# A change to a kernel

A Trainium2 kernel in raw Bass. Each change is traced through the code before it is run; then its result is given, and at the end why.

## The inputs

From the reference program:

~~~python
D_MODEL = 1024
BATCH = 1
SEQ = 1024
DEPTH = 2
CTX_LEN = 256
GRID_W = 64
GMLP_HEADS = 4
GMLP_HEAD_DIM = 64
GMLP_CHUNK = 128
W_A = GMLP_HEADS * GMLP_HEAD_DIM
DIFF_HEADS = 4
DIFF_HEAD_DIM = 64
DIFF_V_DIM = 2 * DIFF_HEAD_DIM
W_B = DIFF_HEADS * DIFF_V_DIM
CONV_GROUPS = 4
CONV_GROUP_DIM = 64
CONV_WIDTH = 3
W_C = CONV_GROUPS * CONV_GROUP_DIM
D_MIX = W_A + W_B + W_C
D_IN = 3 * W_A + 4 * W_B + 4 * W_C
KV_START = 3 * W_A + W_B
KV_END = KV_START + 2 * W_B
Q_BLOCK = 128
ROPE_BASE = 10000.0
ROPE_PAIRS = DIFF_HEAD_DIM // 4
EPS = 1e-6
kernel_name = "hybrid_parallel_heads_dit_trunk"
_drawn_inputs = setup_inputs
def setup_inputs(seed: int = 0) -> dict:
    key = jax.random.key(seed)
    ks = jax.random.split(key, 24)
    f32 = jnp.float32
    nrm = lambda k, shape, s: jax.random.normal(k, shape, f32) * s
    return {
        "x": nrm(ks[0], (BATCH, SEQ, D_MODEL), 1.0),
        "c": nrm(ks[1], (BATCH, D_MODEL), 1.0),
        "ctx": nrm(ks[2], (BATCH, CTX_LEN, D_MODEL), 1.0),
        "c_ctx": nrm(ks[3], (D_MODEL,), 1.0),
        "w_mod": nrm(ks[4], (DEPTH, D_MODEL, 3 * D_MODEL), 0.5 * D_MODEL ** -0.5),
        "b_mod": nrm(ks[5], (DEPTH, 3 * D_MODEL), 0.02),
        "norm_g": 1.0 + nrm(ks[6], (DEPTH, D_MODEL), 0.02),
        "w_in": nrm(ks[7], (DEPTH, D_MODEL, D_IN), D_MODEL ** -0.5),
        "w_out": nrm(ks[8], (DEPTH, D_MIX, D_MODEL), D_MIX ** -0.5),
        "sgu_norm_g": 1.0 + nrm(ks[9], (DEPTH, W_A), 0.02),
        "sgu_w": nrm(ks[10], (DEPTH, GMLP_HEADS, GMLP_CHUNK, GMLP_CHUNK), GMLP_CHUNK ** -0.5),
        "sgu_b": 1.0 + nrm(ks[11], (DEPTH, GMLP_HEADS, GMLP_CHUNK), 0.02),
        "lambda_q1": nrm(ks[12], (DEPTH, DIFF_HEAD_DIM), 0.1),
        "lambda_k1": nrm(ks[13], (DEPTH, DIFF_HEAD_DIM), 0.1),
        "lambda_q2": nrm(ks[14], (DEPTH, DIFF_HEAD_DIM), 0.1),
        "lambda_k2": nrm(ks[15], (DEPTH, DIFF_HEAD_DIM), 0.1),
        "subln_g": 1.0 + nrm(ks[16], (DEPTH, DIFF_V_DIM), 0.02),
        "conv_w": nrm(ks[17], (DEPTH, CONV_WIDTH, W_C), CONV_WIDTH ** -0.5),
        "conv_b": nrm(ks[18], (DEPTH, W_C), 0.02),
        "final_g": 1.0 + nrm(ks[19], (D_MODEL,), 0.02),
    }
def setup_inputs(seed=0):
    import zlib
    import numpy as np
    out = dict(_drawn_inputs(seed))
    spreads = {}
    factors = {'ctx': 2.97,
     'norm_g': 6.203,
     'sgu_norm_g': 64.0,
     'sgu_b': 64.0,
     'lambda_q1': 7.455,
     'lambda_k1': 5.764,
     'lambda_q2': 6.372,
     'lambda_k2': 8.0,
     'subln_g': 64.0,
     'conv_b': 63.278,
     'final_g': 8.046}
    for name, (base, spread) in spreads.items():
        noise = np.random.default_rng([zlib.crc32(name.encode()), seed]).standard_normal(out[name].shape)
        drawn = base * np.exp(spread * noise) if base else spread * noise
        out[name] = __import__('jax').numpy.asarray(drawn.astype(out[name].dtype))
    for name, factor in factors.items():
        out[name] = (out[name] * factor).astype(out[name].dtype)
    return out
~~~

## The kernel

This version passes the check below. Parts that the changes do not touch are left out, as marked.

~~~python
import math
from contextlib import ExitStack
import numpy as np
import concourse.bass as bass
from concourse import mybir
F32 = mybir.dt.float32
F32R = mybir.dt.float32r
ACT = mybir.ActivationFunctionType
ALU = mybir.AluOpType
AX = mybir.AxisListType
P = 128
D = 1024
KT = D // P
DEPTH = 2
CTX_TILES = 2
LAT_TILES = 8
TILES = CTX_TILES + LAT_TILES
ROWS = TILES * P
D_IN = 3840
GRID_W = 64
HEADS = 4
HD = 64
EPS = 1e-6
GW = 512
COL_U, COL_AZ, COL_Q, COL_K, COL_V, COL_BZ, COL_CB, COL_CX = 0, 512, 768, 1280, 1792, 2304, 2816, 3328
GROUPS = [(COL_U, 512), (COL_AZ, 256), (COL_CB, 512), (COL_CX, 512), (COL_BZ, 512),
          (COL_Q, 512), (COL_K, 512), (COL_V, 512), (0, 512), (512, 512)]
G_UV, G_AZ, G_CBC, G_CXZ, G_BZ, G_Q, G_K, G_V, G_O0, G_O1 = range(10)
NG = len(GROUPS)
NORM_BANKS = [(0, 7), (5, 6, 7)]
NORM_CHUNKS = [(0, 2), (2, 6), (6, 10)]
SC = 1.0 / math.sqrt(HD)
V_BSH, V_BSC, V_G, V_SUB, V_CW, V_CB, V_SB, V_ROWS = 0, 8, 16, 24, 25, 31, 33, 37
def q_tiles(l):
    return list(range(TILES)) if l < DEPTH - 1 else list(range(CTX_TILES, TILES))
def row_chunks(l):
    c = [(0, 256, 0, 256), (256, 512, 1, 0), (768, 512, 2, 0)]
    return c if l < DEPTH - 1 else c[1:]
def lam_init(l):
    return 0.8 - 0.6 * math.exp(-0.3 * l)
def q_turns(l):
    return [(0, 4), (4, 8), (8, 10)] if l < DEPTH - 1 else [(2, 6), (6, 10)]
Y_ORDER = (0, 1, 2, 3, 4, 6, 7, 5)
WM_COLS, WM_SLOTS = 1024, 8
WM_TILES = KT * 3 * D // WM_COLS
K_TURNS = [(0, 4), (4, 8), (8, 10)]
LOW_KEYS = 6
PREP_BANKS = (0, 1, 2, 6, 7)
def key_turns(t):
    return [(0, 2)] if t < CTX_TILES else [(0, 4), (4, LOW_KEYS), (LOW_KEYS, TILES)]
def chunk_of(t):
    return (0, 2) if t < 2 else ((2, 6) if t < 6 else (6, 10))
def norm_order(l):
    return NORM_CHUNKS if l == 0 else NORM_CHUNKS[1:] + NORM_CHUNKS[:1]
def n_xn_due(l, i):
    return sum(b - a for a, b in norm_order(l)[:i + 1])
def chunk_due(l, n):
    t = q_tiles(l)[n] if n >= 0 else None
    return chunk_of(t) if t is not None and chunk_of(t)[1] == t + 1 else None
def prep_turns(l):
    return [(i, m, r0, r1) for i, turns in enumerate((q_turns(l), K_TURNS)) for m in range(2) for r0, r1 in turns]
# ... lines 62 to 77 left out
def build(nc, x, c, ctx_in, c_ctx, w_mod, b_mod, norm_g, w_in, w_out, sgu_g, sgu_w, sgu_b,
          lq1, lk1, lq2, lk2, subln_g, conv_w, conv_b, final_g, cos_t, sin_t, out,
          x1_d, yT_d, bz_d, gate_d):
    with ExitStack() as st:
        def sb(name, shape, dt=F32):
            return st.enter_context(nc.sbuf_tensor(name, shape, dt))
        def sem(name):
            return st.enter_context(nc.semaphore(name))
        H = sb("H", [P, 2 * KT * ROWS], F32R)
        QX = sb("QX", [P, TILES * 3 * GW])
        with nc.sbuf_tensor("WM", [P, WM_SLOTS, WM_COLS], F32) as WM:
            pass
        W = sb("W", [P, 2, KT, GW], F32R)
        RAW = sb("RAW", [P, 4 * ROWS])
        SM = sb("SM", [P, ROWS + LAT_TILES * P])
# ... lines 93 to 99 left out
        stat = sb("stat", [P, 3, TILES])
        lamE = sb("lamE", [P, DEPTH, 4])
        nlam = sb("nlam", [P, DEPTH])
        gsub = sb("gsub", [P, DEPTH])
        nmax = sb("nmax", [P, 2, 2])
        Z = sb("Z", [P, 2, 2])
        rz = sb("rz", [P, 4, 2])
        ez = sb("ez", [P, TILES])
        PS = st.enter_context(nc.psum_tensor("PS", [P, 8, 512], F32))
        PF = PS[:, :, :].rearrange("p b n -> p (b n)")
        Hs = H[:, :].rearrange("p (s k n) -> p s k n", s=2, k=KT)
        X = QX[:, 0:TILES * D].rearrange("p (r d) -> p r d", d=D)
        XT = TILES * D
# ... lines 113 to 130 left out
        def head_cols(h, off):
            return slice(off, off + P) if h is None else bass.ds(h * P + off, P)
        def swapped(h, i):
            if i == 0 and h is not None:
                return qkv[:, CTX_TILES:TILES, bass.ds(h * P + GW, P)]
            return SM[:, ROWS * i:ROWS * i + LAT_TILES * P].rearrange("p (r n) -> p r n", n=P)
        def y_rows(k, t0):
            at = P * (k - 2) if 2 <= k < 6 else GW + P * (k % 4)
            return qkv[:, t0:TILES, at:at + P]
# ... lines 140 to 144 left out
        mod_turned, mod_cols = sem("mod_turned"), sem("mod_cols")
# ... lines 146 to 157 left out
            "y_out", "bzh_in", "o_full", "o_z",
            "o_x"]
        once = [
            "f_sq", "f_ms", "f_root", "f_rstd", "f_y", "f_out", "fg_in", "x_out"]
        common = {n: sem(n) for n in shared + once}
        common["x_in"] = [sem(f"x_in{i}") for i in range(3)]
        common["y_in"] = [sem(f"y_in{i}") for i in range(4)]
        S = [{**common, **{n: sem(f"L{l}_{n}") for n in own}} for l in range(DEPTH)]
        def unit_base(l):
            nq = len(q_tiles(l))
            base, n = [], 0
            for units in (nq, nq, 4, 4, 4, nq, TILES, TILES):
                base.append(n)
                n += units
            return base + [n]
        def group_end(l, g):
            if g >= G_O0:
                return S[l]["o_full"], len(q_tiles(l)) * (g - G_O0 + 1)
            return S[l]["p_full"], unit_base(l)[g + 1]
        block = st.enter_context(nc.Block())
        @block.sync
        def _(sp):
# ... lines 180 to 192 left out
            def load_gate_bias(l):
                sp.dma_start(gate_row[l], b_mod[l, 2 * D:3 * D].partition_broadcast(2)).then_inc(bgate_in[l], 16)
# ... lines 195 to 219 left out
            def load_group(l, g):
                n = NG * l + g
                sp.wait_ge(w_lo, KT * n)
                col, w = GROUPS[g]
                src = (w_out if g >= G_O0 else w_in)[l, :, col:col + w]
                sp.dma_start(wraw[:, :, 0:w], src.rearrange("(k p) n -> p k n", p=P)).then_inc(w_raw, 16)
            for l in range(DEPTH):
# ... lines 227 to 255 left out
                def load_bz(h):
                    sp.wait_ge(s["v_lo"], h + (1 + 4 * l))
                    sp.dma_start(qkv[:, ts[0]:TILES, bass.ds(h * P + 2 * GW, P)],
                                 bz_d[bass.ds(h, 1), :, lo_row:ROWS].rearrange("o p (r n) -> p (o r) n", n=P)).then_inc(s["bzh_in"], 16)
                with sp.Fori(0, HEADS - 1) as h:
                    load_bz(h)
# ... lines 262 to 265 left out
                for i, k in enumerate((0, 1, 6, 7)):
                    sp.dma_start(y_rows(k, ts[0]), yT_d[i, :, lo_row:ROWS].rearrange("p (r n) -> p r n", n=P)).then_inc(s["y_in"][i], 16)
                sp.wait_ge(s["yb_ready"], HEADS)
                sp.wait_ge(gate_out, 32)
# ... lines 270 to 272 left out
                if l == 0:
                    sp.dma_start(X[:, 0:2, :], ctx_in[0].rearrange("(r p) d -> p r d", p=P)).then_inc(s["x_in"][0], 16)
                else:
                    sp.wait_ge(S[0]["x_out"], 16 * TILES)
                for i, (a, b) in enumerate(NORM_CHUNKS[1:]):
                    src = xv[:, a - 2:b - 2, :] if l == 0 else x1_d[a:b].rearrange("r p d -> p r d")
                    sp.dma_start(X[:, a:b, :], src).then_inc(s["x_in"][i + 1], 16)
                load_group(l, G_O1)
                if l == 0:
                    load_group(l + 1, G_UV)
                    for n, r in enumerate(ts):
                        sp.wait_ge(s["o_x"], nq + n + 1)
                        sp.dma_start(x1_d[r], X[:, r, :]).then_inc(s["x_out"], 16)
                else:
                    sp.dma_start(QX[:, XT + 1024:XT + 2048], final_g.partition_broadcast(P)).then_inc(s["fg_in"], 16)
                    for n, r in enumerate(ts):
                        sp.wait_ge(s["f_y"], n + 1)
                        sp.dma_start(out[0, P * n:P * (n + 1), :], X[:, r, :]).then_inc(s["f_out"], 16)
                    sp.wait_ge(s["f_out"], 16 * nq)
        @block.gpsimd
        def _(pool):
            nc.gpsimd.memset(ident[:, :], 0.0).then_inc(ident_ready, 1)
            pool.wait_ge(ident_ready, 1)
            nc.gpsimd.affine_select(out=ident[:, :], in_=ident[:, :], compare_op=ALU.not_equal, fill=1.0,
                                    base=0, pattern=[[-1, P]], channel_multiplier=1).then_inc(ident_ready, 1)
            nc.gpsimd.memset(ones[:, :], 1.0 / P).then_inc(ident_ready, 1)
            pool.wait_ge(tab_in, 32)
            for l in range(DEPTH):
# ... lines 301 to 305 left out
                def swap_halves(h, off, i):
                    src = qkv[:, CTX_TILES:TILES, head_cols(h, off + GW * i)].rearrange("p r (a f e) -> p r a f e", f=2, e=16)
                    dst = swapped(h, i).rearrange("p r (a f e) -> p r a f e", f=2, e=16)
                    tab = sinT[:, :, :].rearrange("p r (a f e) -> p r a f e", f=2, e=16)
                    for m in range(2):
                        for f in range(2):
                            nc.gpsimd.tensor_tensor(dst[:, :, 2 * m:2 * m + 2, f, :], src[:, :, 2 * m:2 * m + 2, 1 - f, :],
                                                    tab[:, :, :, f, :], ALU.mult).then_inc(s["rope_swap"], 1)
                swap_halves(None, 0, 0)
                swap_halves(None, 0, 1)
                def head(h, last):
                    full = 0
                    for n in range(nq):
                        if n + n0 >= CTX_TILES:
                            b = n % 2
                            pool.wait_ge(s["coef"], h * nq + (n + 1))
                            e0, e1 = prob[:, b, 0, P * LOW_KEYS:], prob[:, b, 1, P * LOW_KEYS:]
                            nc.gpsimd.tensor_tensor(e1, e1, rz[:, 3, b:b + 1].to_broadcast([P, ROWS - P * LOW_KEYS]), ALU.mult).then_inc(s["comb_mul"], 1)
                            pool.wait_ge(s["comb_mul"], h * LAT_TILES + (full + 1))
                            nc.gpsimd.tensor_tensor(e0, e0, e1, ALU.add).then_inc(s["comb"], 1)
                            full += 1
                        if n == 0:
# ... lines 328 to 338 left out
                    pool.wait_ge(s["sq_done"], h * (3 - l) + (3 - l))
                    nc.gpsimd.tensor_tensor(y, y, SM[:, P * n0:ROWS].rearrange("p (r n) -> p r n", n=P), ALU.mult).then_inc(s["yb_ready"], 1)
                with pool.Fori(0, HEADS - 1) as h:
                    head(h, False)
                head(HEADS - 1, True)
        @block.tensor
        def _(pe):
# ... lines 346 to 352 left out
            def mod_tile(j):
                k, c = j % WM_TILES // 3, j % 3
                pe.wait_ge(wm_in[j % WM_SLOTS], 16 * (j // WM_SLOTS + 1))
                for b in range(2):
                    t = mm(PS[0:2, 1 + 2 * c + b, :], condT[:, :, k], WM[:, j % WM_SLOTS, 512 * b:512 * (b + 1)],
                           start=(k == 0), stop=(k == KT - 1))
                t.then_inc(wm_used, 1)
            def mod_turn(l):
                pe.wait_ge(mod_rows, 4 * (l + 1))
                for n in range(16):
                    t = nc.tensor.transpose(PS[:, 7, 2 * n:2 * n + 2], mod_row[:, P * n:P * (n + 1)], ident[0:2, 0:2])
                t.then_inc(mod_turned, 1)
# ... lines 365 to 369 left out
            def three(o, wt, mv, start, stop):
                mm(o, wt(0), mv(0), start=start, stop=False)
                mm(o, wt(0), mv(1), start=False, stop=False)
                return mm(o, wt(1), mv(0), start=False, stop=stop)
            def rows_unit(bank, r, w, wait_n, last_of_group):
                for k in range(KT):
                    if wait_n is not None:
                        pe.wait_ge(w_lo, wait_n + k + 1)
                    t = three(PS[:, bank, 0:w], lambda i: Hs[:, i, k, P * r:P * (r + 1)],
                              lambda i: W[:, i, k, 0:w], k == 0, k == KT - 1)
                    if last_of_group and k < KT - 1:
                        t.then_inc(w_used, 1)
                return t
            def cols_unit(bank, ct, l, wait_n, last_of_group):
                for k in range(KT):
                    if wait_n is not None:
                        pe.wait_ge(w_lo, wait_n + k + 1)
                    for r0, n, b, o in row_chunks(l):
                        t = three(PS[:, bank + b, o:o + n], lambda i: W[:, i, k, P * ct:P * (ct + 1)],
                                  lambda i: Hs[:, i, k, r0:r0 + n], k == 0, k == KT - 1)
                    if last_of_group and k < KT - 1:
                        t.then_inc(w_used, 1)
                return t
            for l in range(DEPTH):
# ... lines 394 to 398 left out
                if l == 0:
                    pe.wait_ge(mod_cols, 3)
                def norm_turn(n):
                    (a, b), k = order[n]
                    if k == 0:
                        pe.wait_ge(s["n_xn"], 10 * l + n_xn_due(l, n // KT))
                    if n >= len(banks):
                        pe.wait_ge(s["n_h"], n - len(banks) + 1 + 24 * l)
                    for r in range(a, b):
                        t = nc.tensor.transpose(PS[:, banks[n % len(banks)], P * (r - a):P * (r - a + 1)],
                                                X[:, r, P * k:P * (k + 1)], ident[:, :])
                    t.then_inc(s["n_turned"], 1)
# ... lines 411 to 419 left out
                for g in (G_UV, G_AZ):
                    for n, r in enumerate(ts):
                        u = ub[g] + n
                        for i in range(3):
                            if turns:
                                norm_turn(turns.pop(0))
                        if u >= 5:
                            pe.wait_ge(s["p_free"], u - 4)
                        if g == G_UV:
                            pe.wait_ge(s["n_lo"], 24 * l + KT * (norm_order(l).index(chunk_of(r)) + 1))
                        t = rows_unit(u % 5, r, GROUPS[g][1], KT * (NG * l + g) if n == 0 else None, n == nq - 1)
                        t.then_inc(s["p_full"], 1)
                        if (l, g, n) == (0, G_UV, 0):
                            mod_turn(1)
                if l == 0:
                    pe.wait_ge(mod_cols, 6)
                    pe.wait_ge(gate_rows, 4)
                pe.wait_ge(s["p_free"], ub[G_CBC])
# ... lines 438 to 492 left out
                def slot(h):
                    _, bank, back = plan[used[0]]
                    pe.wait_ge(s["slot_free"], h * nslot + (nprep + used[0] - back + 1))
                    used[0] += 1
                    return bank
# ... lines 498 to 516 left out
                    def scores(n, m):
                        if n:
                            pe.wait_ge(s[f"exp{m}"], h * nq + n)
                        tile = ts[n]
                        for r0, w in (((0, 256),) if tile < CTX_TILES else ((0, 512), (512, 512), (1024, 256))):
                            o = 1536 * m + r0
                            for part in range(2):
                                t = mm(PF[:, o:o + w], qst[:, m, P * tile:P * (tile + 1)],
                                       kst[:, part, m, r0:r0 + w], start=(part == 0), stop=(part == 1))
                        t.then_inc(s[f"s_full{m}"], 1)
                    def turn(n, k0, k1):
                        b = slot(h)
                        for kk in range(k0, k1):
                            t = nc.tensor.transpose(PS[:, b, P * (kk - k0):P * (kk - k0 + 1)],
                                                    prob[:, n % 2, 0, P * kk:P * (kk + 1)], ident[:, :])
                        t.then_inc(s["slot_full"], 1)
                    def values(chunk):
                        a, e = chunk
                        w = P * (e - a)
                        nk = CTX_TILES if a < CTX_TILES else TILES
                        pe.wait_ge(s["slot_free"], h * nslot + (nprep + used[0]))
                        pe.wait_ge(s["v_lo"], h + (1 + 4 * l))
                        b = slot(h)
                        for kk in range(nk):
                            t = three(PS[:, b, 0:w], lambda i: vhl[:, i, kk, :], lambda i: aT[:, i, kk, 0:w],
                                      kk == 0, kk == nk - 1)
                        t.then_inc(s["slot_full"], 1)
# ... lines 544 to 592 left out
        def _(act):
            A = nc.scalar.activation
            act.wait_ge(setup_turned, 1)
            A(condT[:, :, :], PS[:, 0, 128:144].rearrange("p (j k) -> p j k", j=2), ACT.Silu).then_inc(cond_ready, 1)
            act.wait_ge(lam_dve, 2 * DEPTH)
            for l in range(DEPTH):
                A(lamE[:, l, 2:4], lamE[:, l, 0:2], ACT.Exp).then_inc(lam_exp, 1)
            def norm_stats(l):
                s, done = S[l], 0
                for i, (a, b) in enumerate(norm_order(l)):
                    if l == 0:
                        act.wait_ge(s["x_in"][i], 16)
                    for r in range(a, b):
                        if l:
                            act.wait_ge(S[l - 1]["o_x"], len(q_tiles(l - 1)) + r + 1)
                        if done:
                            act.wait_ge(s["n_sq"], done + 10 * l)
                        A(QX[:, XT:XT + D], X[:, r, :], ACT.Square, accum_out=stat[:, 0, r:r + 1]).then_inc(s["n_sq"], 1)
                        done += 1
                    act.wait_ge(s["n_ms"], i + 1 + 3 * l)
                    A(stat[:, 1, a:b], stat[:, 1, a:b], ACT.Sqrt).then_inc(s["n_root"], 1)
            def copy_mod_rows(l):
                act.wait_ge(wm_used, WM_TILES * (l + 1))
                if l:
                    act.wait_ge(mod_turned, l)
                for b in range(4):
                    A(mod_row[:, 512 * b:512 * (b + 1)], PS[0:2, 1 + b, :], ACT.Copy).then_inc(mod_rows, 1)
            def split_hi(l, g):
                n = NG * l + g
                w = GROUPS[g][1]
                act.wait_ge(w_raw, 16 * (n + 1))
                for k in range(KT):
                    if n and k < KT - 1:
                        act.wait_ge(w_used, (KT - 1) * (n - 1) + k + 1)
                    elif n:
                        act.wait_ge(*group_end(*divmod(n - 1, NG)))
                    A(W[:, 0, k, 0:w], wraw[:, k, 0:w], ACT.Copy).then_inc(w_hi, 1)
            norm_stats(0)
            copy_mod_rows(0)
            for l in range(DEPTH):
                s = S[l]
                ts = q_tiles(l)
                nq, ub = len(ts), unit_base(l)
                lo = ts[0] * P
                if l:
                    norm_stats(l)
                else:
                    act.wait_ge(mod_cols, 3)
                for n, ((a, b), k) in enumerate([(c, k) for c in norm_order(l) for k in range(KT)]):
                    j = 1 if a < CTX_TILES else 0
                    w = P * (b - a)
# ... lines 644 to 652 left out
                for n, r in enumerate(ts):
# ... lines 654 to 658 left out
                    if n:
                        act.wait_ge(s["sg_sq"], n)
                    A(QX[:, 7680:7936], uv[:, r, 256:512], ACT.Square, accum_out=stat[:, 2, r:r + 1]).then_inc(s["sg_sq"], 1)
                act.wait_ge(s["sg_ms"], 1 + 1 * l)
                A(stat[:, 0, ts[0]:], stat[:, 0, ts[0]:], ACT.Sqrt).then_inc(s["sg_root"], 1)
# ... lines 664 to 728 left out
                def ctx_rows(h, off):
                    for i in range(2):
                        src = qkv[:, 0:CTX_TILES, head_cols(h, off + GW * (i if l == 0 else 1))]
                        for m in range(2):
                            t = A(rope[:, i, 0:CTX_TILES, P * m:P * (m + 1)].rearrange("p r (d n) -> p r d n", d=2),
                                  src[:, :, HD * m:HD * (m + 1)].unsqueeze(2).to_broadcast([P, CTX_TILES, 2, HD]), ACT.Copy)
                        t.then_inc(s["ctx_qk"], 1)
                def split_y(i):
                    k = Y_ORDER[i]
                    if k in (0, 1, 6, 7):
                        act.wait_ge(s["y_in"][(0, 1, 6, 7).index(k)], 16 + 16 * l)
                    else:
                        act.wait_ge(s["yb_ready"], k - 1)
                    A(Hs[:, 0, k, lo:].rearrange("p (r n) -> p r n", n=P), y_rows(k, ts[0]), ACT.Copy).then_inc(s["y_hi"], 1)
                def prep(full, at):
                    for n, (i, m, r0, r1) in enumerate(prep_turns(l)):
                        act.wait_ge(s["slot_full"], full + (at + n + 1))
                        src = PS[:, PREP_BANKS[n % 5], 0:P * (r1 - r0)]
                        if i == 0:
                            A(qst[:, m, P * r0:P * r1], src, ACT.Copy, scale=SC).then_inc(s["slot_hi"], 1)
                        else:
                            A(kst[:, 0, m, P * r0:P * r1], src, ACT.Copy).then_inc(s["slot_hi"], 1)
# ... lines 751 to 753 left out
                def head(h, last):
                    n = nprep
                    def exps(q, m):
                        w = 256 if ts[q] < CTX_TILES else ROWS
                        act.wait_ge(s[f"max{m}"], h * nq + (q + 1))
                        A(prob[:, q % 2, m, 0:w], PF[:, 1536 * m:1536 * m + w], ACT.Exp,
                          bias=nmax[:, m, q % 2:q % 2 + 1], accum_out=Z[:, m, q % 2:q % 2 + 1]).then_inc(s[f"exp{m}"], 1)
                    def turned_hi(q, k0, k1, n):
                        c0 = (ts[q] - chunk_of(ts[q])[0]) * P
                        act.wait_ge(s["slot_full"], h * nslot + (n + 1))
                        A(aT[:, 0, k0:k1, c0:c0 + P], PS[:, 6 + (n - nprep) % 2, 0:P * (k1 - k0)].rearrange("p (k q) -> p k q", q=P),
                          ACT.Copy).then_inc(s["slot_hi"], 1)
                    def squares(chunk, n):
                        w = P * (chunk[1] - chunk[0])
                        act.wait_ge(s["slot_full"], h * nslot + (n + 1))
                        A(SM[:, P * chunk[0]:P * chunk[1]], PS[:, 6 + (n - nprep) % 2, 0:w], ACT.Square).then_inc(s["slot_hi"], 1)
# ... lines 770 to 802 left out
                    act.wait_ge(s["ms_full"], h + 1)
                    A(r, PF[:, 1536 + lo:1536 + ROWS], ACT.Ln).then_inc(s["ln_done"], 1)
                    act.wait_ge(s["ln_done"], h + 2)
                    A(r, r, ACT.Exp, scale=-0.5).then_inc(s["rstd_done"], 1)
# ... lines 807 to 809 left out
                split_y(7)
                split_hi(l, G_O1)
                if l < DEPTH - 1:
                    split_hi(l + 1, G_UV)
                else:
                    for n, r in enumerate(ts):
                        act.wait_ge(s["o_x"], nq + n + 1)
                        if n:
                            act.wait_ge(s["f_sq"], n)
                        A(QX[:, XT + 2048:XT + 3072], X[:, r, :], ACT.Square, accum_out=stat[:, 0, r:r + 1]).then_inc(s["f_sq"], 1)
                        act.wait_ge(s["f_ms"], n + 1)
                        A(stat[:, 1, r:r + 1], stat[:, 1, r:r + 1], ACT.Sqrt).then_inc(s["f_root"], 1)
        @block.vector
        def _(dve):
            V = nc.vector
            dve.wait_ge(vec_in, 16 * 22)
            for l in range(DEPTH):
                lv = SM[:, 256 * l:256 * (l + 1)].rearrange("p (a b n) -> p a b n", a=2, b=2)
                o = SM[:, 512 + P * l:512 + P * (l + 1)].rearrange("p (a n) -> p a n", a=2)
                V.tensor_tensor(o, lv[:, :, 0, :], lv[:, :, 1, :], ALU.mult).then_inc(lam_dve, 1)
                dve.wait_ge(lam_dve, 2 * l + 1)
                V.reduce_sum(lamE[:, l, 0:2], o, AX.X).then_inc(lam_dve, 1)
# ... lines 832 to 838 left out
            dve.wait_ge(setup_cols, 1)
            for l in range(DEPTH):
                V.tensor_scalar(gsub[:, l:l + 1], vc[:, l, V_SUB:V_SUB + 1], 1.0 - lam_init(l), None, ALU.mult).then_inc(setup_cols, 1)
            def norm_scale(l):
                s, done = S[l], 0
                for i, (a, b) in enumerate(norm_order(l)):
                    dve.wait_ge(s["n_sq"], n_xn_due(l, i) + 10 * l)
                    V.tensor_scalar(stat[:, 1, a:b], stat[:, 0, a:b], 1.0 / D, EPS, ALU.mult, ALU.add).then_inc(s["n_ms"], 1)
                    dve.wait_ge(s["n_root"], i + 1 + 3 * l)
                    V.reciprocal(stat[:, 1, a:b], stat[:, 1, a:b]).then_inc(s["n_rstd"], 1)
                    dve.wait_ge(s["n_rstd"], i + 1 + 3 * l)
                    if l:
                        dve.wait_ge(S[l - 1]["x_out"], 16 * TILES)
                    for r in range(a, b):
                        V.tensor_scalar(X[:, r, :], X[:, r, :], stat[:, 1, r:r + 1], None, ALU.mult).then_inc(s["n_xn"], 1)
            def add_gates(l):
                dve.wait_ge(bgate_in[l], 16)
                dve.wait_ge(wm_used, WM_TILES * (l + 1))
                for b in range(2):
                    g = gate_row[l][:, 512 * b:512 * (b + 1)]
                    V.tensor_tensor(g, PS[0:2, 5 + b, :], g, ALU.add).then_inc(gate_rows, 1)
            def mod_columns(l):
                dve.wait_ge(mod_turned, l + 1)
                for part in range(2):
                    V.tensor_tensor(shA[:, l, part, :, :], PS[:, 7, 16 * part:16 * part + 16].rearrange("p (k j) -> p j k", j=2),
                                    vc[:, l, 8 * part:8 * part + 8].unsqueeze(1).to_broadcast([P, 2, KT]), ALU.add).then_inc(mod_cols, 1)
                dve.wait_ge(mod_cols, 3 * l + 2)
                V.scalar_tensor_tensor(out=shA[:, l, 1, :, :], in0=shA[:, l, 1, :, :], scalar=1.0,
                                       in1=vc[:, l, V_G:V_G + 8].unsqueeze(1).to_broadcast([P, 2, KT]),
                                       op0=ALU.add, op1=ALU.mult).then_inc(mod_cols, 1)
            def split_lo(l, g):
                n = NG * l + g
                w = GROUPS[g][1]
                for k in range(KT):
                    dve.wait_ge(w_hi, KT * n + k + 1)
                    V.tensor_tensor(W[:, 1, k, 0:w], wraw[:, k, 0:w], W[:, 0, k, 0:w].bitcast(F32), ALU.subtract).then_inc(w_lo, 1)
            norm_scale(0)
            add_gates(0)
            mod_columns(0)
            for l in range(DEPTH):
                s = S[l]
                ts = q_tiles(l)
                nq, ub = len(ts), unit_base(l)
                lo = ts[0] * P
                if l:
                    norm_scale(l)
                for n, ((a, b), k) in enumerate([(c, k) for c in norm_order(l) for k in range(KT)]):
                    ht = QX[:, XT + 1024 + 512 * (n % 4):XT + 1024 + 512 * (n % 4) + P * (b - a)]
                    dve.wait_ge(s["n_h"], n + 1 + 24 * l)
                    V.tensor_copy(Hs[:, 0, k, P * a:P * b], ht).then_inc(s["n_hi"], 1)
                    dve.wait_ge(s["n_hi"], n + 1 + 24 * l)
# ... lines 890 to 895 left out
                dve.wait_ge(s["sg_sq"], nq)
                V.tensor_scalar(stat[:, 0, ts[0]:], stat[:, 2, ts[0]:], 1.0 / 256, EPS, ALU.mult, ALU.add).then_inc(s["sg_ms"], 1)
                dve.wait_ge(s["sg_root"], 1 + 1 * l)
                V.reciprocal(stat[:, 0, ts[0]:], stat[:, 0, ts[0]:]).then_inc(s["sg_rstd"], 1)
                dve.wait_ge(s["sg_rstd"], 1 + 1 * l)
                dve.wait_ge(s["sg_in"], 32 + 32 * l)
                for r in ts:
                    V.scalar_tensor_tensor(out=uv[:, r, 256:512], in0=uv[:, r, 256:512], scalar=stat[:, 0, r:r + 1],
                                           in1=sguG[:, :], op0=ALU.mult, op1=ALU.mult).then_inc(s["sg_v"], 1)
                split_lo(l, G_CBC)
                half = nq // 2
# ... lines 907 to 955 left out
                def rope_muls(h, off):
                    for i in range(2):
                        dve.wait_ge(s["rope_swap"], 4 * (i + 1) + 32 * l if h is None else h * 8 + (8 + 4 * (i + 1) + 32 * l))
                        x = qkv[:, CTX_TILES:TILES, head_cols(h, off + GW * i)].rearrange("p r (m n) -> p r m n", m=2)
                        V.tensor_tensor(x, x, cosT[:, :, :].unsqueeze(2).to_broadcast([P, LAT_TILES, 2, HD]), ALU.mult).then_inc(s["rope_mul"], 1)
                def rope_adds(h, off):
                    for i in range(2):
                        dve.wait_ge(s["rope_mul"], i + 1 + 8 * l if h is None else h * 2 + (i + 3 + 8 * l))
                        x = qkv[:, CTX_TILES:TILES, head_cols(h, off + GW * i)]
                        for m in range(2):
                            dst = rope[:, i, CTX_TILES:TILES, P * m:P * (m + 1)].rearrange("p r (d n) -> p r d n", d=2)
                            c, w = [a[:, :, HD * m:HD * (m + 1)].unsqueeze(2).to_broadcast([P, LAT_TILES, 2, HD])
                                    for a in (x, swapped(h, i))]
                            t = V.tensor_tensor(dst, c, w, ALU.add)
                        t.then_inc(s["rope_ready"], 1)
                def prep_lo(full, at):
                    for n, (i, m, r0, r1) in enumerate(prep_turns(l)):
                        dve.wait_ge(s["slot_hi"], full + (at + n + 1))
                        src = PS[HD * (1 - i):P, PREP_BANKS[n % 5], 0:P * (r1 - r0)]
                        if i == 0:
                            q = qst[HD:P, m, P * r0:P * r1]
                            V.scalar_tensor_tensor(out=q, in0=src, scalar=SC, in1=q.bitcast(F32),
                                                   op0=ALU.mult, op1=ALU.subtract).then_inc(s["slot_free"], 1)
                        else:
                            V.tensor_tensor(kst[:, 1, m, P * r0:P * r1], src,
                                            kst[:, 0, m, P * r0:P * r1].bitcast(F32), ALU.subtract).then_inc(s["slot_free"], 1)
# ... lines 982 to 984 left out
                def head(h, last):
                    n = nprep
                    def maxima(q, m):
                        w = 256 if ts[q] < CTX_TILES else ROWS
                        dve.wait_ge(s[f"s_full{m}"], h * nq + (q + 1))
                        V.tensor_reduce(nmax[:, m, q % 2:q % 2 + 1], PF[:, 1536 * m:1536 * m + w], AX.X, ALU.max,
                                        negate=True).then_inc(s[f"max{m}"], 1)
                    def combine(q):
                        b = q % 2
                        w = 256 if ts[q] < CTX_TILES else P * LOW_KEYS
                        z0, z1 = Z[:, 0, b:b + 1], Z[:, 1, b:b + 1]
                        at = h * nq + (q + 1)
                        dve.wait_ge(s["exp0"], at)
                        V.tensor_scalar(rz[:, 1, b:b + 1], z0, nlam[:, l:l + 1], None, ALU.mult)
                        V.scalar_tensor_tensor(out=ez[:, ts[q]:ts[q] + 1], in0=z0, scalar=EPS * P, in1=z0, op0=ALU.mult, op1=ALU.mult)
                        dve.wait_ge(s["exp1"], at)
                        V.reciprocal(rz[:, 0, b:b + 1], z1).then_inc(s["rz_done"], 1)
                        dve.wait_ge(s["rz_done"], at)
                        V.tensor_tensor(rz[:, 3, b:b + 1], rz[:, 1, b:b + 1], rz[:, 0, b:b + 1], ALU.mult).then_inc(s["coef"], 1)
                        e0, e1 = prob[:, b, 0, 0:w], prob[:, b, 1, 0:w]
                        dve.wait_ge(s["coef"], at)
                        V.scalar_tensor_tensor(out=e0, in0=e1, scalar=rz[:, 3, b:b + 1], in1=e0,
                                               op0=ALU.mult, op1=ALU.add).then_inc(s["comb_low"], 1)
                    def turned_lo(q, k0, k1, n):
                        c0 = (ts[q] - chunk_of(ts[q])[0]) * P
                        dve.wait_ge(s["slot_hi"], h * nslot + (n + 1))
                        V.tensor_tensor(aT[:, 1, k0:k1, c0:c0 + P],
                                        PS[:, 6 + (n - nprep) % 2, 0:P * (k1 - k0)].rearrange("p (k q) -> p k q", q=P),
                                        aT[:, 0, k0:k1, c0:c0 + P].bitcast(F32), ALU.subtract).then_inc(s["slot_free"], 1)
                    def outputs(chunk, n):
# ... lines 1015 to 1017 left out
                        V.scalar_tensor_tensor(out=qkv[:, a:e, bass.ds(h * P, P)],
                                               in0=PS[:, 6 + (n - nprep) % 2, 0:P * (e - a)].rearrange("p (r n) -> p r n", n=P),
                                               scalar=gsub[:, l:l + 1], in1=qkv[:, a:e, bass.ds(h * P + 2 * GW, P)],
                                               op0=ALU.mult, op1=ALU.mult).then_inc(s["slot_free"], 1)
                        for r in range(a, e):
                            sq = SM[:, P * r:P * (r + 1)]
# ... lines 1024 to 1057 left out
                def y_low(i):
                    k = Y_ORDER[i]
                    dve.wait_ge(s["y_hi"], i + 1 + 8 * l)
                    y = Hs[:, :, k, lo:].rearrange("p s (r n) -> p s r n", n=P)
                    V.tensor_tensor(y[:, 1, :, :], y_rows(k, ts[0]), y[:, 0, :, :].bitcast(F32), ALU.subtract).then_inc(s["y_lo"], 1)
# ... lines 1063 to 1065 left out
                dve.wait_ge(s["rstd_done"], HEADS)
                V.tensor_tensor(y, y, SM[:, lo:ROWS].rearrange("p (r n) -> p r n", n=P), ALU.mult).then_inc(s["yb_ready"], 1)
                y_low(KT - 1)
                dve.wait_ge(s["gate_in"], 32 + 32 * l)
                dve.wait_ge(s["y_lo"], KT + 8 * l)
                for g in range(2):
                    for n, r in enumerate(ts):
                        if g == 0 and n == nq - 1:
                            split_lo(l, G_O1)
                        if g == 1 and n == nq - 1 and l < DEPTH - 1:
                            split_lo(l + 1, G_UV)
                        u = nq * g + n
                        z = QX[:, XT + 4096 + 512 * (u % 2):XT + 4608 + 512 * (u % 2)]
                        j = 1 if r < CTX_TILES else 0
                        dve.wait_ge(s["o_full"], u + 1)
                        if u >= 2:
                            dve.wait_ge(s["o_x"], u - 1)
                        V.tensor_tensor(z, PS[:, u % 5, :], SM[:, D * j + GW * g:D * j + GW * (g + 1)], ALU.mult).then_inc(s["o_z"], 1)
                        dve.wait_ge(s["o_z"], u + 1)
                        if g == 0:
                            c = NORM_CHUNKS.index(chunk_of(r))
                            dve.wait_ge(s["x_in"][c], 32 + 16 * l)
                        xs = X[:, r, GW * g:GW * (g + 1)]
                        V.tensor_tensor(xs, xs, z, ALU.add).then_inc(s["o_x"], 1)
                        if g == 1 and l == DEPTH - 1:
                            dve.wait_ge(s["f_sq"], n + 1)
                            V.tensor_scalar(stat[:, 1, r:r + 1], stat[:, 0, r:r + 1], 1.0 / D, EPS, ALU.mult, ALU.add).then_inc(s["f_ms"], 1)
                            dve.wait_ge(s["f_root"], n + 1)
                            V.reciprocal(stat[:, 1, r:r + 1], stat[:, 1, r:r + 1]).then_inc(s["f_rstd"], 1)
                            dve.wait_ge(s["f_rstd"], n + 1)
                            dve.wait_ge(s["fg_in"], 16)
                            V.scalar_tensor_tensor(out=X[:, r, :], in0=X[:, r, :], scalar=stat[:, 1, r:r + 1],
                                                   in1=QX[:, XT + 1024:XT + 2048], op0=ALU.mult, op1=ALU.mult).then_inc(s["f_y"], 1)
def rope_tables():
    row = np.repeat(np.arange(LAT_TILES * P // GRID_W), GRID_W).astype(np.float32)
    col = np.tile(np.arange(GRID_W), LAT_TILES * P // GRID_W).astype(np.float32)
    n = HD // 4
    inv = (np.float32(10000.0) ** (-np.arange(n, dtype=np.float32) / np.float32(n))).astype(np.float32)
    cos, sin = [], []
    for pos in (row, col):
        ang = pos[:, None] * inv
        cos += [np.cos(ang), np.cos(ang)]
        sin += [-np.sin(ang), np.sin(ang)]
    lay = lambda a: np.ascontiguousarray(np.concatenate(a, 1).astype(np.float32).reshape(LAT_TILES, P, HD).transpose(1, 0, 2))
    return lay(cos), lay(sin)
_INS = ["x", "c", "ctx", "c_ctx", "w_mod", "b_mod", "norm_g", "w_in", "w_out", "sgu_norm_g", "sgu_w", "sgu_b",
        "lambda_q1", "lambda_k1", "lambda_q2", "lambda_k2", "subln_g", "conv_w", "conv_b", "final_g"]
def kernel(**inputs):
# ... lines 1114 to 1118 left out
    for name, a in [(n, np.ascontiguousarray(inputs[n])) for n in _INS] + [("cos_t", cos), ("sin_t", sin)]:
        arrays[f"in_{name}"] = a
        args.append(nc.dram_tensor(f"in_{name}", a.shape, mybir.dt.from_np(a.dtype), kind="ExternalInput").ap())
    args.append(nc.dram_tensor("out_0", (1, LAT_TILES * P, D), F32, kind="ExternalOutput").ap())
    for name, shape in (("x1_d", (TILES, P, D)), ("yT_d", (4, P, ROWS)), ("bz_d", (HEADS, P, ROWS)),
                        ("gate_d", (DEPTH, 2, D))):
        args.append(nc.dram_tensor(name, shape, F32, kind="Internal").ap())
# ... lines 1126 to 1129 left out
~~~

## The check

Each version is built for the chip and then run in the instruction-level simulator with its race detector on. The run must end, and the outputs must be finite and agree with the reference within bounds. A version can fail by a data race, a semaphore race, a deadlock, NaN or inf, wrong values, a read of memory that it has not written, or a refusal by the build. The simulator fills memory that was never written with NaN and refuses most reads of bytes that still belong to an earlier tile.

## Change 1, to the kernel above

~~~diff
--- before.py
+++ after.py
@@ -103,7 +103,7 @@
         gsub = sb("gsub", [P, DEPTH])
         nmax = sb("nmax", [P, 2, 2])
         Z = sb("Z", [P, 2, 2])
-        rz = sb("rz", [P, 4, 2])
+        rz = sb("rz", [P, 2, 2])
         ez = sb("ez", [P, TILES])
         PS = st.enter_context(nc.psum_tensor("PS", [P, 8, 512], F32))
         PF = PS[:, :, :].rearrange("p b n -> p (b n)")
@@ -158,9 +158,10 @@
             "y_out", "bzh_in", "o_full", "o_z",
             "o_x"]
         once = [
-            "f_sq", "f_ms", "f_root", "f_rstd", "f_y", "f_out", "fg_in", "x_out"]
+            "f_sq", "f_ms", "f_root", "f_rstd", "f_y", "f_out", "fg_in"]
         common = {n: sem(n) for n in shared + once}
         common["x_in"] = [sem(f"x_in{i}") for i in range(3)]
+        common["x_out"] = [sem(f"x_out{i}") for i in range(2)]
         common["y_in"] = [sem(f"y_in{i}") for i in range(4)]
         S = [{**common, **{n: sem(f"L{l}_{n}") for n in own}} for l in range(DEPTH)]
         def unit_base(l):
@@ -273,7 +274,8 @@
                 if l == 0:
                     sp.dma_start(X[:, 0:2, :], ctx_in[0].rearrange("(r p) d -> p r d", p=P)).then_inc(s["x_in"][0], 16)
                 else:
-                    sp.wait_ge(S[0]["x_out"], 16 * TILES)
+                    sp.wait_ge(S[0]["x_out"][0], 16 * 6)
+                    sp.wait_ge(S[0]["x_out"][1], 16 * 4)
                 for i, (a, b) in enumerate(NORM_CHUNKS[1:]):
                     src = xv[:, a - 2:b - 2, :] if l == 0 else x1_d[a:b].rearrange("r p d -> p r d")
                     sp.dma_start(X[:, a:b, :], src).then_inc(s["x_in"][i + 1], 16)
@@ -282,7 +284,7 @@
                     load_group(l + 1, G_UV)
                     for n, r in enumerate(ts):
                         sp.wait_ge(s["o_x"], nq + n + 1)
-                        sp.dma_start(x1_d[r], X[:, r, :]).then_inc(s["x_out"], 16)
+                        sp.dma_start(x1_d[r], X[:, r, :]).then_inc(s["x_out"][r // 6], 16)
                 else:
                     sp.dma_start(QX[:, XT + 1024:XT + 2048], final_g.partition_broadcast(P)).then_inc(s["fg_in"], 16)
                     for n, r in enumerate(ts):
@@ -320,7 +322,7 @@
                             b = n % 2
                             pool.wait_ge(s["coef"], h * nq + (n + 1))
                             e0, e1 = prob[:, b, 0, P * LOW_KEYS:], prob[:, b, 1, P * LOW_KEYS:]
-                            nc.gpsimd.tensor_tensor(e1, e1, rz[:, 3, b:b + 1].to_broadcast([P, ROWS - P * LOW_KEYS]), ALU.mult).then_inc(s["comb_mul"], 1)
+                            nc.gpsimd.tensor_tensor(e1, e1, rz[:, 1, b:b + 1].to_broadcast([P, ROWS - P * LOW_KEYS]), ALU.mult).then_inc(s["comb_mul"], 1)
                             pool.wait_ge(s["comb_mul"], h * LAT_TILES + (full + 1))
                             nc.gpsimd.tensor_tensor(e0, e0, e1, ALU.add).then_inc(s["comb"], 1)
                             full += 1
@@ -421,7 +423,7 @@
                     for n, r in enumerate(ts):
                         u = ub[g] + n
                         for i in range(3):
-                            if turns:
+                            if turns and n:
                                 norm_turn(turns.pop(0))
                         if u >= 5:
                             pe.wait_ge(s["p_free"], u - 4)
@@ -597,20 +599,14 @@
             act.wait_ge(lam_dve, 2 * DEPTH)
             for l in range(DEPTH):
                 A(lamE[:, l, 2:4], lamE[:, l, 0:2], ACT.Exp).then_inc(lam_exp, 1)
-            def norm_stats(l):
-                s, done = S[l], 0
-                for i, (a, b) in enumerate(norm_order(l)):
-                    if l == 0:
-                        act.wait_ge(s["x_in"][i], 16)
-                    for r in range(a, b):
-                        if l:
-                            act.wait_ge(S[l - 1]["o_x"], len(q_tiles(l - 1)) + r + 1)
-                        if done:
-                            act.wait_ge(s["n_sq"], done + 10 * l)
-                        A(QX[:, XT:XT + D], X[:, r, :], ACT.Square, accum_out=stat[:, 0, r:r + 1]).then_inc(s["n_sq"], 1)
-                        done += 1
-                    act.wait_ge(s["n_ms"], i + 1 + 3 * l)
-                    A(stat[:, 1, a:b], stat[:, 1, a:b], ACT.Sqrt).then_inc(s["n_root"], 1)
+            def norm_square(l, r):
+                if r:
+                    act.wait_ge(S[l]["n_sq"], r + 10 * l)
+                A(QX[:, XT:XT + D], X[:, r, :], ACT.Square, accum_out=stat[:, 0, r:r + 1]).then_inc(S[l]["n_sq"], 1)
+            def norm_root(l, i):
+                a, b = norm_order(l)[i]
+                act.wait_ge(S[l]["n_ms"], i + 1 + 3 * l)
+                A(stat[:, 1, a:b], stat[:, 1, a:b], ACT.Sqrt).then_inc(S[l]["n_root"], 1)
             def copy_mod_rows(l):
                 act.wait_ge(wm_used, WM_TILES * (l + 1))
                 if l:
@@ -627,17 +623,18 @@
                     elif n:
                         act.wait_ge(*group_end(*divmod(n - 1, NG)))
                     A(W[:, 0, k, 0:w], wraw[:, k, 0:w], ACT.Copy).then_inc(w_hi, 1)
-            norm_stats(0)
+            for i, (a, b) in enumerate(NORM_CHUNKS):
+                act.wait_ge(S[0]["x_in"][i], 16)
+                for r in range(a, b):
+                    norm_square(0, r)
+                norm_root(0, i)
             copy_mod_rows(0)
             for l in range(DEPTH):
                 s = S[l]
                 ts = q_tiles(l)
                 nq, ub = len(ts), unit_base(l)
                 lo = ts[0] * P
-                if l:
-                    norm_stats(l)
-                else:
-                    act.wait_ge(mod_cols, 3)
+                act.wait_ge(mod_cols, 3 * (l + 1))
                 for n, ((a, b), k) in enumerate([(c, k) for c in norm_order(l) for k in range(KT)]):
                     j = 1 if a < CTX_TILES else 0
                     w = P * (b - a)
@@ -810,7 +807,15 @@
                 split_y(7)
                 split_hi(l, G_O1)
                 if l < DEPTH - 1:
-                    split_hi(l + 1, G_UV)
+                    for n, r in enumerate(ts):
+                        if n == nq - 1:
+                            split_hi(l + 1, G_UV)
+                        act.wait_ge(s["o_x"], nq + n + 1)
+                        norm_square(l + 1, r)
+                        if r + 1 == norm_order(l + 1)[0][1]:
+                            norm_root(l + 1, 0)
+                    norm_root(l + 1, 1)
+                    norm_root(l + 1, 2)
                 else:
                     for n, r in enumerate(ts):
                         act.wait_ge(s["o_x"], nq + n + 1)
@@ -839,18 +844,21 @@
             dve.wait_ge(setup_cols, 1)
             for l in range(DEPTH):
                 V.tensor_scalar(gsub[:, l:l + 1], vc[:, l, V_SUB:V_SUB + 1], 1.0 - lam_init(l), None, ALU.mult).then_inc(setup_cols, 1)
-            def norm_scale(l):
-                s, done = S[l], 0
-                for i, (a, b) in enumerate(norm_order(l)):
-                    dve.wait_ge(s["n_sq"], n_xn_due(l, i) + 10 * l)
-                    V.tensor_scalar(stat[:, 1, a:b], stat[:, 0, a:b], 1.0 / D, EPS, ALU.mult, ALU.add).then_inc(s["n_ms"], 1)
-                    dve.wait_ge(s["n_root"], i + 1 + 3 * l)
-                    V.reciprocal(stat[:, 1, a:b], stat[:, 1, a:b]).then_inc(s["n_rstd"], 1)
-                    dve.wait_ge(s["n_rstd"], i + 1 + 3 * l)
-                    if l:
-                        dve.wait_ge(S[l - 1]["x_out"], 16 * TILES)
-                    for r in range(a, b):
-                        V.tensor_scalar(X[:, r, :], X[:, r, :], stat[:, 1, r:r + 1], None, ALU.mult).then_inc(s["n_xn"], 1)
+            def norm_rstd(l, i):
+                s, (a, b) = S[l], norm_order(l)[i]
+                dve.wait_ge(s["n_sq"], b + 10 * l)
+                V.tensor_scalar(stat[:, 1, a:b], stat[:, 0, a:b], 1.0 / D, EPS, ALU.mult, ALU.add).then_inc(s["n_ms"], 1)
+                dve.wait_ge(s["n_root"], i + 1 + 3 * l)
+                V.reciprocal(stat[:, 1, a:b], stat[:, 1, a:b]).then_inc(s["n_rstd"], 1)
+            def norm_scale(l, i):
+                s, (a, b) = S[l], norm_order(l)[i]
+                dve.wait_ge(s["n_rstd"], i + 1 + 3 * l)
+                if l:
+                    dve.wait_ge(s["x_out"][0], 16 * 6)
+                    if i:
+                        dve.wait_ge(s["x_out"][1], 16 * 4)
+                for r in range(a, b):
+                    V.tensor_scalar(X[:, r, :], X[:, r, :], stat[:, 1, r:r + 1], None, ALU.mult).then_inc(s["n_xn"], 1)
             def add_gates(l):
                 dve.wait_ge(bgate_in[l], 16)
                 dve.wait_ge(wm_used, WM_TILES * (l + 1))
@@ -872,7 +880,9 @@
                 for k in range(KT):
                     dve.wait_ge(w_hi, KT * n + k + 1)
                     V.tensor_tensor(W[:, 1, k, 0:w], wraw[:, k, 0:w], W[:, 0, k, 0:w].bitcast(F32), ALU.subtract).then_inc(w_lo, 1)
-            norm_scale(0)
+            for i in range(len(NORM_CHUNKS)):
+                norm_rstd(0, i)
+                norm_scale(0, i)
             add_gates(0)
             mod_columns(0)
             for l in range(DEPTH):
@@ -881,8 +891,12 @@
                 nq, ub = len(ts), unit_base(l)
                 lo = ts[0] * P
                 if l:
-                    norm_scale(l)
+                    norm_rstd(l, 1)
+                    norm_rstd(l, 2)
                 for n, ((a, b), k) in enumerate([(c, k) for c in norm_order(l) for k in range(KT)]):
+                    if l and n == KT:
+                        norm_scale(l, 1)
+                        norm_scale(l, 2)
                     ht = QX[:, XT + 1024 + 512 * (n % 4):XT + 1024 + 512 * (n % 4) + P * (b - a)]
                     dve.wait_ge(s["n_h"], n + 1 + 24 * l)
                     V.tensor_copy(Hs[:, 0, k, P * a:P * b], ht).then_inc(s["n_hi"], 1)
@@ -995,15 +1009,15 @@
                         z0, z1 = Z[:, 0, b:b + 1], Z[:, 1, b:b + 1]
                         at = h * nq + (q + 1)
                         dve.wait_ge(s["exp0"], at)
-                        V.tensor_scalar(rz[:, 1, b:b + 1], z0, nlam[:, l:l + 1], None, ALU.mult)
                         V.scalar_tensor_tensor(out=ez[:, ts[q]:ts[q] + 1], in0=z0, scalar=EPS * P, in1=z0, op0=ALU.mult, op1=ALU.mult)
                         dve.wait_ge(s["exp1"], at)
                         V.reciprocal(rz[:, 0, b:b + 1], z1).then_inc(s["rz_done"], 1)
                         dve.wait_ge(s["rz_done"], at)
-                        V.tensor_tensor(rz[:, 3, b:b + 1], rz[:, 1, b:b + 1], rz[:, 0, b:b + 1], ALU.mult).then_inc(s["coef"], 1)
+                        V.scalar_tensor_tensor(out=rz[:, 1, b:b + 1], in0=rz[:, 0, b:b + 1], scalar=nlam[:, l:l + 1], in1=z0,
+                                               op0=ALU.mult, op1=ALU.mult).then_inc(s["coef"], 1)
                         e0, e1 = prob[:, b, 0, 0:w], prob[:, b, 1, 0:w]
                         dve.wait_ge(s["coef"], at)
-                        V.scalar_tensor_tensor(out=e0, in0=e1, scalar=rz[:, 3, b:b + 1], in1=e0,
+                        V.scalar_tensor_tensor(out=e0, in0=e1, scalar=rz[:, 1, b:b + 1], in1=e0,
                                                op0=ALU.mult, op1=ALU.add).then_inc(s["comb_low"], 1)
                     def turned_lo(q, k0, k1, n):
                         c0 = (ts[q] - chunk_of(ts[q])[0]) * P
@@ -1073,6 +1087,8 @@
                         if g == 0 and n == nq - 1:
                             split_lo(l, G_O1)
                         if g == 1 and n == nq - 1 and l < DEPTH - 1:
+                            norm_rstd(l + 1, 0)
+                            norm_scale(l + 1, 0)
                             split_lo(l + 1, G_UV)
                         u = nq * g + n
                         z = QX[:, XT + 4096 + 512 * (u % 2):XT + 4608 + 512 * (u % 2)]
~~~

### Trace

1. The hunks, in order.
 - `rz` goes from [P,4,2] to [P,2,2].
 - `x_out` becomes two semaphores, indexed by `r // 6`. The SP waits become 96 and 64.
 - The Pool combine reads `rz[:, 1]`.
 - The PE loop over G_UV and G_AZ gets `if turns and n`, which skips three `norm_turn` calls at n = 0.
 - ACT: `norm_stats` becomes `norm_square` and `norm_root`. Layer 1's squares move into layer 0's output phase, around `split_hi(1, G_UV)`. The wait becomes `mod_cols` 3*(l+1).
 - DVE: `norm_scale` is split into `norm_rstd` and `norm_scale`. Chunk 0 of layer 1 runs at the last output unit of layer 0, and the others run at the start of layer 1 and at n == KT.
 - `combine` forms the coefficient in one instruction.

2. `rz`. The remaining indices are 0 and 1, both inside [P,2,2]. The coefficient is (1/z1 * nlam) * z0, the same product as before. Operands are all SBUF, with a [P,1] scalar, so it is legal on VectorE. The reciprocal is covered by `rz_done` and z0 by `exp0`. Pool and `comb_low` both wait on `coef`. z0 is now read later. ACT may overwrite Z[:,0,b] only at q+2, when it also overwrites `prob[:, b]`, and that data is held by a `comb_low` that itself waits on `coef`. The wait guarding `prob` is in the left-out part of head.

3. `x_out`. Rows 0..5 give 6*16 = 96 on index 0 and rows 6..9 give 64 on index 1, so both full counts are required and the Trainium skill's rule about partial DMA counts is respected. `norm_scale(1, 0)` scales rows 2..5 after index 0 reaches 96. Chunks (6,10) and (0,2) wait for both. No row is scaled under its own store.

4. ACT squares for layer 1. The order is r = 0..9, and each waits `o_x` >= 10+n+1, so both halves of row r are final. The scratch QX[10240:11264] lies outside X (0..10239), outside `ht` (11264..13311) and outside z (14336..15359). Readers of `y_rows` in that area are finished, since DVE waits `y_lo` for all of KT before the first output unit. Successive squares are chained by `n_sq` r+10.

5. Can the new statistics lock DVE and ACT together? DVE at g=1, n=9 has issued `o_x` up to 19. `norm_rstd(1,0)` waits `n_sq` 16, which needs ACT rows 0..5, or `o_x` 16. Then `n_ms` reaches 4, ACT at r=5 does `norm_root(1,0)`, and `n_root` reaches 4. `norm_scale(1,0)` needs SP stores for `o_x` up to 16; SP's earlier `load_group(1, G_UV)` waits `w_lo` 80, given by `split_lo(0, G_O1)` in g=0. ACT goes on to rows 6..8 (`o_x` 19), then `split_hi(1, G_UV)` before waiting for 20. Its k=7 waits `o_full` 20, which comes from PE's unit 19. DVE's `split_lo(1, G_UV)` follows and then `o_x` 20. There is no cycle here.

6. Rest of layer 1's norm on DVE. `norm_rstd(1,1)` waits `n_sq` 20, and `norm_rstd(1,2)` waits 12. ACT's `norm_root(1,1)` and `(1,2)` wait `n_ms` 5 and 6 in the same order. PE's first chunk needs `n_xn` 14, given by 10+4. The second needs 18, given after DVE's n = 7 is issued. Those eight copies need only chunk-0 turns. `mod_cols` reaches 6 in layer 0, where PE already waits for 6.

7. Now `if turns and n`. In layer 0, banks are (0, 7) and unit 0 writes bank 0. `norm_turn` waits only `n_h`, never `p_free`, so a turn placed after unit 0 would write an unread bank 0. Layer 0's turns therefore should be issued before the loop. The lines that fill `turns` (411 to 419) are left out.

8. Layer 1: `ts` = 2..9, 8 units, order (2,6), (6,10), (0,2), 24 turns. Unit n=0 has r=2 and waits `n_lo` >= 24+8, so the 8 turns of chunk 0 must precede it. The natural preamble is exactly these KT turns, leaving 16. Is unit r=6 (n=4) served? It needs 16 turns in total, and 8 + 12 have been issued by then, so yes.

9. Is the last turn issued before PE blocks on something else? In layer 1 `u` = n, and at u = 5 the code does `pe.wait_ge(s["p_free"], u - 4)`, i.e. `p_free` >= 1. `p_free` carries no layer offset, so it starts at 0 for the layer. Before the change, n = 0..5 offered 18 pops, so all 16 turns were out by then. After the change n = 1..5 offers 15. One turn, the 24th (chunk (0,2), k=7), remains for n = 6, behind the wait at u = 5.

10. Who frees bank 0? The first evacuation of G_UV would have to precede the 24th turn. ACT's printed loop over all 24 `(c, k)` comes before its `for n, r in enumerate(ts):` loop over units, and DVE's 24-trip loop likewise waits `n_h` up to 24+24. ACT's scratch QX[:, 7680:7936] lies in X row 7, so that unit loop already reuses X's bytes, which requires the turns to be over. ACT's `n_h` number 24 needs `n_turned` number 24, which PE has not issued. PE waits for `p_free` 1, ACT and DVE for the 24th turn: a cycle.

11. What could break this? A preamble that issues nine or more turns in layer 1, or an evacuation inside left-out lines 644 to 652. The second would be awkward because of the reuse of X. The first cannot be excluded from the printed lines, but the old arithmetic (three per unit, six units before the first `p_free` wait, 18 >= 16) fits a preamble of KT. TensorE's queue lets only weight loads pass ahead, so a later transpose cannot overtake the wait.

12. Weighing. `rz`, `x_out`, the squares and the chunked scaling all close on their waits. The one fault found is the missing pop at n = 0, which puts the last norm turn of layer 1 behind a `p_free` that depends on it. If the preamble is KT turns, this holds on every schedule. The forecast is a deadlock in layer 1, with the unseen preamble as the remaining doubt.

Verdict before the run: it deadlocks (chance of passing: 30 in 100).

### Result

The version deadlocked.

~~~text
DeadlockException: Deadlock detected!
simulate(): machine quiescent with 17 timeline(s) still parked — deadlock:
  core 0 I-10376: parked on SemWait { wait: SyncWait { sync_type: semaphore, id: 136, ant_name: Some("n_h"), wait_mode: sem_ge_imm, wait_value: Some(48), wait_reg: None }, receive_overhead_ns: 7 }
  core 0 I-279: parked on SemWait { wait: SyncWait { sync_type: semaphore, id: 160, ant_name: Some("n_lo"), wait_mode: sem_ge_imm, wait_value: Some(48), wait_reg: None }, receive_overhead_ns: 0 }
  core 0 I-4549: parked on SemWait { wait: SyncWait { sync_type: semaphore, id: 209, ant_name: Some("L1_p_free"), wait_mode: sem_ge_imm, wait_value: Some(1), wait_reg: None }, receive_overhead_ns: 12 }
  core 0 I-606: parked on SemWait { wait: SyncWait { sync_type: semaphore, id: 208, ant_name: Some("L1_p_full"), wait_mode: sem_ge_imm, wait_value: Some(56), wait_reg: None }, receive_overhead_ns: 8 }
[cut]
~~~

## Trying a fix

Steps 9 and 10 found this fault. The line parked on `L1_p_free` for 1 is the wait at u = 5. The line parked on `n_h` for 48 matches DVE's n = 23, `n + 1 + 24 * l`. `if turns and n` set it off; sixteen turns need room in n = 1..5.

~~~diff
--- before.py
+++ after.py
@@ -423,5 +423,5 @@
                     for n, r in enumerate(ts):
                         u = ub[g] + n
-                        for i in range(3):
+                        for i in range(4):
                             if turns and n:
                                 norm_turn(turns.pop(0))
~~~

Four turns before each of units 1 to 4 issue all sixteen that a preamble of KT turns leaves, ahead of the `p_free` wait at u = 5, and unit 0 still goes first. Each turn waits only for `n_xn` and `n_h`, which need no projection unit, and layer 1's turn banks 5 to 7 are apart from `u % 5`. The risk is the left-out preamble, or a later fault that the deadlock hid; both seem small. Chance of passing: 88 in 100.

The patched version passed the check.

The run confirms that the patched order lets layer 1 finish, with values within bounds; it was not run on a chip. The patch cures the fault and keeps the skip at n = 0. Four pops before each of units 1 to 4 give 4, 8, 12 and 16 turns; three from n = 0 gave 6, 9, 12 and 15, so only unit 4 sits behind one turn more than in the kernel above.

## Why change 1 failed

The deciding rule comes from the code: a queue runs in order, so every transpose on which the first layer-1 evacuation depends has to be issued before the first `pe.wait_ge(s["p_free"], u - 4)`. The three pops at n = 0 protected this before the change, with two to spare if the left-out preamble issues KT turns. A chip would likely hang too (not run), since the Trainium skill's guide to debugging hangs lists unsatisfiable semaphore waits as a usual cause.

The trace in hindsight. The forecast was right and by the true cause. Step 9 decided it, and step 10 supplied the other half of the cycle. Two details are off. Step 7 says `norm_turn` waits only `n_h`, but it also waits `n_xn` at k == 0. Neither is a wait on `p_free`, so the conclusion stands. Step 10 says that the scratch in X row 7 requires the turns to be over, but by itself it requires only those that read row 7, in chunk (6,10); the last eight read rows 0 and 1. The cycle rests on the order of the printed loops, not on that scratch.

Steps 7, 8, 9 and 11 rested on left-out lines: the preamble that fills `turns` was assumed to issue KT turns. Step 11 also left open an evacuation hidden in lines 644 to 652. The deadlock speaks against both escapes in layer 1: the run parked at the waits that the trace foresaw, and the patched version, which changes only the pop count, passes. Steps 2 to 6 found no fault, and the patched version keeps those edits; the pass covers them together, not each alone.

To carry over. When a change skips or moves interleaved work in a queue, recount how many items are issued before that queue's first wait that depends on them all, using the layer with the smallest slack.
